# A change to a kernel

A Trainium2 kernel in Tile. Each change is traced through the code before it is run; then its result is given, and at the end why.

## The inputs

From the reference program:

~~~python
D_MODEL = 2048
BATCH = 1
SEQ = 256
DEPTH = 2
N_A_LAYERS = DEPTH // 2
N_B_LAYERS = DEPTH - N_A_LAYERS
NORM_EPS = 1e-6
RWKV_HEAD_SIZE = 64
RWKV_HEADS = D_MODEL // RWKV_HEAD_SIZE
DECAY_LORA = 96
AAA_LORA = 96
MV_LORA = 64
GN_EPS = 64e-5
NSA_HEADS = 16
NSA_GROUPS = 4
NSA_REP = NSA_HEADS // NSA_GROUPS
NSA_HEAD_DIM = D_MODEL // NSA_HEADS
NSA_WIDTH = NSA_HEADS * NSA_HEAD_DIM
KV_WIDTH = NSA_GROUPS * NSA_HEAD_DIM
N_BRANCH = 3
CMP_BLOCK = 32
CMP_STRIDE = 16
CMP_HIDDEN = 256
SEL_BLOCK = 64
SEL_TOP_N = 16
WINDOW = 512
Q_BLOCK = 64
ROPE_DIM = NSA_HEAD_DIM // 4
ROPE_THETA = 500000.0
NEG_INF = -1e30
FORCE_BONUS = 1e4
kernel_name = 'hybrid_rwkv7_nsa_yoco'
_drawn_inputs = setup_inputs
def setup_inputs(seed: int = 0) -> dict:
    key = jax.random.key(seed)
    ks = jax.random.split(key, 32)
    D = D_MODEL
    na, nb = N_A_LAYERS, N_B_LAYERS
    nv = max(na - 1, 0)
    nrm = lambda i, shape, s: jax.random.normal(ks[i], shape, jnp.float32) * s
    return {
        'x': nrm(0, (BATCH, SEQ, D), 1.0),
        'a_norm_g': 1.0 + nrm(1, (na, D), 0.02),
        'a_mu': jax.random.uniform(ks[2], (na, 6, D), jnp.float32),
        'a_w_rkvz': nrm(3, (na, 4, D, D), D ** -0.5),
        'a_w0': jax.random.uniform(ks[4], (na, D), jnp.float32, minval=-6.0, maxval=0.0),
        'a_w1': nrm(5, (na, D, DECAY_LORA), D ** -0.5),
        'a_w2': nrm(6, (na, DECAY_LORA, D), 0.1 * DECAY_LORA ** -0.5),
        'a_a0': nrm(7, (na, D), 0.1),
        'a_a1': nrm(8, (na, D, AAA_LORA), D ** -0.5),
        'a_a2': nrm(9, (na, AAA_LORA, D), 0.1 * AAA_LORA ** -0.5),
        'a_v0': nrm(10, (nv, D), 0.1),
        'a_v1': nrm(11, (nv, D, MV_LORA), D ** -0.5),
        'a_v2': nrm(12, (nv, MV_LORA, D), 0.1 * MV_LORA ** -0.5),
        'a_k_k': 0.85 + nrm(13, (na, D), 0.02),
        'a_k_a': 1.0 + nrm(14, (na, D), 0.02),
        'a_r_k': nrm(15, (na, RWKV_HEADS, RWKV_HEAD_SIZE), 0.1),
        'a_ln_g': 1.0 + nrm(16, (na, D), 0.02),
        'a_ln_b': nrm(17, (na, D), 0.02),
        'a_w_o': nrm(18, (na, D, D), D ** -0.5),
        'kv_norm_g': 1.0 + nrm(19, (D,), 0.02),
        'kv_w': nrm(20, (D, 6 * KV_WIDTH), D ** -0.5),
        'cmp_pe': nrm(21, (2, CMP_BLOCK, NSA_HEAD_DIM), 0.1),
        'cmp_w1': nrm(22, (2, CMP_BLOCK * NSA_HEAD_DIM, CMP_HIDDEN), (CMP_BLOCK * NSA_HEAD_DIM) ** -0.5),
        'cmp_w2': nrm(23, (2, CMP_HIDDEN, NSA_HEAD_DIM), CMP_HIDDEN ** -0.5),
        'b_norm_g': 1.0 + nrm(24, (nb, D), 0.02),
        'b_w_in': nrm(25, (nb, D, 2 * NSA_WIDTH + N_BRANCH * NSA_HEADS), D ** -0.5),
        'b_gate_b': nrm(26, (nb, N_BRANCH * NSA_HEADS), 0.1),
        'b_w_o': nrm(27, (nb, NSA_WIDTH, D), NSA_WIDTH ** -0.5),
        'final_g': 1.0 + nrm(28, (D,), 0.02),
    }
def setup_inputs(seed=0):
    import zlib
    import numpy as np
    out = dict(_drawn_inputs(seed))
    spreads = {}
    factors = {'a_norm_g': 2.949,
     'a_w1': 8.0,
     'a_w2': 8.0,
     'a_a0': 2.905,
     'a_a1': 3.117,
     'a_a2': 3.094,
     'a_k_k': 8.0,
     'a_k_a': 5.961,
     'a_ln_g': 6.762,
     'a_ln_b': 6.572,
     'kv_norm_g': 8.0,
     'cmp_pe': 3.892,
     'b_norm_g': 8.0,
     'b_gate_b': 8.0,
     'final_g': 2.738}
    for name, (base, spread) in spreads.items():
        noise = np.random.default_rng([zlib.crc32(name.encode()), seed]).standard_normal(out[name].shape)
        drawn = base * np.exp(spread * noise) if base else spread * noise
        out[name] = jnp.asarray(drawn.astype(out[name].dtype))
    for name, factor in factors.items():
        out[name] = (out[name] * factor).astype(out[name].dtype)
    return out
~~~

## The kernel

This version passes the check below. Parts that the changes do not touch are left out, as marked.

~~~python
import math
from contextlib import ExitStack
import numpy as np
import concourse.bass as bass
import concourse.tile as tile
from concourse import mybir
from concourse._compat import with_exitstack
F32 = mybir.dt.float32
F32R = mybir.dt.float32r
AF = mybir.ActivationFunctionType
OP = mybir.AluOpType
AX = mybir.AxisListType
PSUM = bass.MemoryType.PSUM
T, D, NK = 256, 2048, 16
LORA = 96
CH = 64
NCH = T // CH
# ... lines 18 to 124 left out
class Weights:
# ... lines 126 to 133 left out
    def add(self, ap, per, queue=True):
# ... lines 135 to 160 left out
    def low(self, n=99):
        while self.due and n:
            n -= 1
            lv, src, hv, eng = self.due.pop(0)
            eng.tensor_tensor(lv, src, hv.bitcast(F32), op=OP.subtract)
    def ensure(self, n):
        while self.split < min(n, len(self.order)):
# ... lines 168 to 177 left out
            eng = self.nc.gpsimd if self.split in self.on_pool else self.nc.vector
            self.nc.scalar.activation(hv, src, AF.Copy)
            self.due.append((lv, src, hv, eng))
# ... lines 181 to 188 left out
def hybrid_kernel(ctx: ExitStack, tc: tile.TileContext, a: dict, out: bass.AP):
    nc = tc.nc
    V, S, G, PE = nc.vector, nc.scalar, nc.gpsimd, nc.tensor
# ... lines 192 to 205 left out
    dram = ctx.enter_context(tc.tile_pool(name="dram", bufs=1, space=bass.MemoryType.DRAM))
# ... lines 207 to 214 left out
            pool.tile([128, 512 if kind == "bank" else 1024], F32, name=f"{kind}{n}", bufs=1)
# ... lines 216 to 224 left out
    vd = dram.tile([NK, 128, T], F32, name="vd")
    zd = dram.tile([NK, 128, T], F32, name="zd")
    def store_heads(d, nb, tt, t, eng):
        for i in range(2):
            dst = bass.AP(tensor=d.tensor, offset=d.offset + 4 * nb * 128 * T + (2 * tt + i) * CH,
                          ap=[[T, 64], [64 * T, 8], [1, 64]])
            eng.dma_start(dst, t[64 * i:64 * i + 64, :].rearrange("p (n d) -> p n d", d=64))
# ... lines 232 to 259 left out
    OSEQ = (("L", 0, 10), ("L", 10, 12), ("R", 0, 12), (1, 0, 12), ("L", 12, 14), ("R", 12, 14), (1, 12, 14), (2, 0, 14),
            ("L", 14, 16), ("R", 14, 16), (1, 14, 16), (2, 14, 16))
# ... lines 262 to 264 left out
    for nb, k0, k1 in OSEQ + ((3, 0, 16),):
        W.queue(ow[nb][k0 // 2:k1 // 2] if nb in ("L", "R") else ow[nb][k0:k1])
# ... lines 267 to 337 left out
    def square(tt, c0, c1, i, eng):
        sl = xt[:, tt, c0:c1]
        if eng is S:
# ... lines 341 to 371 left out
    def turn_x(kp):
        px = accp("tp")
        for tt in range(2):
            for i in range(2):
                PE.transpose(px[:, i * 256 + tt * 128:i * 256 + tt * 128 + 128],
                             xt[:, tt, (2 * kp + i) * 128:(2 * kp + i + 1) * 128], ident)
        return px
# ... lines 379 to 383 left out
    def turn_half(px, tt, kp):
        for i in range(2):
            PE.transpose(px[kp][:, i * 256 + tt * 128:i * 256 + tt * 128 + 128],
# ... lines 387 to 392 left out
        S.activation(sl, sl, AF.Copy, scale=rs[:, tt, 1:2])
    def norm_x(k, px, eng):
        S.activation(xn[:, k, 1:], px, AF.Copy, scale=G_A[:, k:k + 1])
        eng.tensor_tensor(xx[:, k, :], xn[:, k, 0:T], xn[:, k, 1:], op=OP.subtract)
# ... lines 397 to 457 left out
    def prep(kp):
        if kp == 2:
            banks(tp=(6,))
        px = turned_x[kp] if kp < 2 else turn_x(kp)
        for i in range(2) if kp else ():
            k = 2 * kp + i
            sl = px[:, i * 256:i * 256 + 256]
# ... lines 465 to 549 left out
    def store_v(nb, ps):
        for tt in range(2):
            t = ph0.tile([128, 512], F32, name="vst", bufs=2)
            S.activation(t, ps[tt], AF.Copy)
            store_heads(vd, nb, tt, t, nc.sync)
# ... lines 555 to 589 left out
            S.activation(th, ps[tt], AF.Tanh, scale=0.5)
            S.activation(th, th, AF.Copy, scale=0.5, bias=0.5)
            V.tensor_tensor(th, ps[tt], th, op=OP.mult)
            store_heads(zd, nb, tt, th, nc.sync)
    sch.run(phase_v())
    ph0.release()
    banks(acc=(2, 0, 1), la=(3,), rn=(4, 7), ab=(5, 6))
    late = tc.alloc_tile_pool(name="late", bufs=1, side="right")
    kph = tc.alloc_tile_pool(name="kph", bufs=1)
    SPW = 512 + NCH * (CH + 1) + 256 + 256
    spd = dram.tile([16, 128, SPW], F32, name="spd")
    abd = dram.tile([16, 128, T], F32, name="abd")
    abdd = [dram.tile([128, 1024], F32, name=f"abdd{i}") for i in range(2)]
    tnd = [dram.tile([128, 32, 32], F32, name=f"tnd{i}") for i in range(2)]
    yvd = [dram.tile([128, 32, 32], F32, name=f"yvd{i}") for i in range(2)]
    kps, w2 = {}, {}
    kdone, a1done, tdone = set(), set(), set()
    def load_pair(u):
        t = kph.tile([LORA, 2, 256], F32, name="w2s", bufs=2)
        nc.sync.dma_start(t[:, 0, :], a["a_w2"][0][:, u * 256:(u + 1) * 256])
        nc.sync.dma_start(t[:, 1, :], a["a_a2"][0][:, u * 256:(u + 1) * 256])
        w2[u] = t
    c3 = lambda x: x.rearrange("p (c t) -> p c t", c=NCH)
    def stage_k(j):
        PE, V, S, G = Ranked(nc.tensor, "skPE"), Ranked(nc.vector, "skE"), Ranked(nc.scalar, "skE"), Ranked(nc.gpsimd, "skE")
        yield lambda: j in kdone and (j < KLAG or (j - KLAG) in a1done)
        tmp = lambda name, bufs=2: kph.tile([128, T], F32, name=name, bufs=bufs)
        sp = kph.tile([128, SPW], F32, name="sp", bufs=3)
        abs_ = tmp("abs")
        BK = sp[:, 0:512].rearrange("p (c x t) -> p c x t", c=NCH, x=2)
        pp = sp[:, 512:512 + NCH * (CH + 1)].rearrange("p (c t) -> p c t", c=NCH)
        kr = sp[:, SPW - 512:SPW - 256]
        at = sp[:, SPW - 256:]
        w2t = w2[j // 2]
        sc = (j % 2) * 128
        la = accp("la")
        PE.matmul(la[:, :256], w2t[:, 0, sc:sc + 128], hw, start=True, stop=True)
        PE.matmul(la[:, 256:], w2t[:, 1, sc:sc + 128], ha, start=True, stop=True)
        sch.t += 860
        pk = kps.pop(j)
        ksb = tmp("ksb")
        sqk = tmp("t1")
        S.activation(ksb, pk, AF.Copy)
        S.activation(sqk, pk, AF.Square, scale=KK[:, j:j + 1])
        rn = accp("rn")
        for tt in range(2):
            PE.matmul(rn[:, 256 + 2 * tt:258 + 2 * tt], sqk[:, tt * 128:(tt + 1) * 128], C("bo"), start=True, stop=True)
        sch.t += 430
        yield 400.0
        sst = kph.tile([128, 2, 2], F32, name="sst", bufs=2)
        rnt = kph.tile([128, 2, 2], F32, name="rnt", bufs=2)
        thw, tha = tmp("thw"), tmp("tha")
        S.activation(thw, la[:, :256], AF.Tanh, scale=0.5, bias=W0H[:, j:j + 1])
        S.activation(tha, la[:, 256:], AF.Tanh, scale=0.5, bias=A0H[:, j:j + 1])
        V.tensor_scalar(sst, rn[:, 256:260].rearrange("p (a b) -> p a b", a=2), 1e-24, None, op0=OP.max)
        G.tensor_tensor(rnt, sst, half[:, 0:4].rearrange("p (a b) -> p a b", a=2), op=OP.pow)
        S.activation(thw, thw, AF.Copy, scale=0.5, bias=0.5)
        cum = tmp("cum")
        V.tensor_tensor_scan(cum, C("rst"), thw, 0.0, op0=OP.mult, op1=OP.add)
        yield 1000.0
        rnx = tmp("rnx")
        S.activation(rnx.rearrange("p (a b n) -> p a b n", a=2, b=2),
                     rnt[:, :, :, None].to_broadcast([128, 2, 2, 64]), AF.Copy)
        for tt in range(2):
            PE.transpose(rn[:, tt * 128:(tt + 1) * 128], rnx[:, tt * 128:(tt + 1) * 128], ident)
        sch.t += 215
        G.memset(pp[:, :, 0:1], 1.0)
        S.activation(pp[:, :, 1:], c3(cum), AF.Exp, scale=-DECAY)
        pinv = tmp("pinv")
        S.activation(pinv, cum, AF.Exp, scale=DECAY)
        an, f = tmp("an"), tmp("f")
        S.activation(an, tha, AF.Copy, scale=-0.5, bias=-0.5)
        S.activation(f, tha, AF.Identity, scale=KAH[:, j:j + 1], bias=KAM[:, j:j + 1])
        V.tensor_tensor(f, ksb, f, op=OP.mult)
        yield 800.0
        nk = tmp("nk")
        V.scalar_tensor_tensor(nk, ksb, KKN[:, j:j + 1], rn[:, :256], op0=OP.mult, op1=OP.mult)
        V.tensor_tensor(c3(at), c3(nk), pp[:, :, 0:CH], op=OP.mult)
        V.tensor_tensor(an, nk, an, op=OP.mult)
        S.activation(kr, f, AF.Copy, scale=RK[:, j:j + 1])
        yield 600.0
        for h in range(2):
            r = slice(64 * h, 64 * h + 64)
            G.tensor_tensor(BK[r, :, h, :], c3(an)[r], c3(pinv)[r], op=OP.mult)
            G.tensor_tensor(BK[r, :, 1 - h, :], c3(f)[r], c3(pinv)[r], op=OP.mult)
        yield 2500.0
        nc.sync.dma_start(spd[j], sp)
        ab = accp("ab")
        for c in range(NCH):
            for h in range(2):
                r = slice(64 * h, 64 * h + 64)
                PE.matmul(ab[r, c * 64:c * 64 + 64], c3(at)[r, c, :], BK[r, c, h, :], start=True, stop=True)
        sch.t += 700
        S.activation(abs_, ab[:, :256], AF.Copy)
        nc.sync.dma_start(abd[j], abs_)
        for h in range(2):
            for q in range(2):
                r0 = 64 * h + 32 * q
                dst = bass.AP(tensor=abdd[j // 8].tensor, offset=abdd[j // 8].offset + (q * 16 + (j % 8) * 2 + h) * 1024,
                              ap=[[32, 32], [32 * 1024, NCH], [1, 32]])
                nc.sync.dma_start(dst, abs_[r0:r0 + 32, :].rearrange("p (c s) -> p c s", c=NCH)[:, :, 32 * q:32 * q + 32])
        a1done.add(j)
    kacc = []
    def phase_k(j):
        if j % 2 == 0:
            load_pair(j // 2)
            kacc[:] = [accp("acc")]
        o = kacc[0][:, (j % 2) * 256:(j % 2) * 256 + 256]
        yield from cols_block("k", o)
        kps[j] = o
        kdone.add(j)
    def stage_t(b):
        PE, V, S, G = Ranked(nc.tensor, "stE"), Ranked(nc.vector, "stE"), Ranked(nc.scalar, "stE"), Ranked(nc.gpsimd, "stE")
        yield lambda: (8 * b + 7) in a1done and (b == 0 or "scan" in phase_done)
        A = late.tile([128, 32, 32], F32, name="invA", bufs=1)
        Tm = late.tile([128, 32, 32], F32, name="invT", bufs=1)
        M1 = late.tile([128, 16, 16], F32, name="invM", bufs=1)
        M2 = late.tile([128, 16, 16], F32, name="invM2", bufs=1)
        X = late.tile([128, 1024], F32, name="invX", bufs=1)
        nc.sync.dma_start(A.rearrange("p a b -> p (a b)"), abdd[b])
        if not b:
            V.memset(Tm, 0.0)
        if b:
            yield lambda: "inv" in phase_done
            V.memset(Tm, 0.0)
        else:
            yield 500.0
        flat = Tm.rearrange("p a b -> p (a b)")
        V.memset(flat[:, 0::33], 1.0)
        fa = A.rearrange("p a b -> p (a b)")
        V.tensor_copy(flat[:, 32::66], fa[:, 32::66])
        yield 1000.0
        pace = lambda ns: PACE[0] * (ns + 60.0) if b else 1.6 * (ns + 60.0)
        def view(t, r0, c0, n, step, rows, colsn, tr=False):
            base = t[:, r0, c0:c0 + 1]
            ap = [list(base.ap[0]), [step * 33, n], [32, rows], [1, colsn]]
            return bass.AP(tensor=base.tensor, offset=base.offset, ap=ap)
        for lv in (2, 4):
            n = 32 // (2 * lv)
            m1 = M1.rearrange("p a b -> p (a b)")[:, :n * lv * lv].rearrange("p (n i j) -> p n i j", n=n, i=lv)
            m2 = M2.rearrange("p a b -> p (a b)")[:, :n * lv * lv].rearrange("p (n i j) -> p n i j", n=n, i=lv)
            x = X[:, :n * lv * lv].rearrange("p (n i j) -> p n i j", n=n, i=lv)
            sh = [128, n, lv, lv]
            for k in range(lv):
                colA = view(A, lv, k, n, 2 * lv, lv, 1).to_broadcast(sh)
                rowT = view(Tm, k, 0, n, 2 * lv, 1, lv).to_broadcast(sh)
                V.tensor_tensor(m1 if k == 0 else x, colA, rowT, op=OP.mult)
                if k:
                    V.tensor_tensor(m1, m1, x, op=OP.add)
                yield pace((1 if k == 0 else 2) * (1.1 * n * lv * lv + 60.0))
            for k in range(lv):
                colT = view(Tm, lv, lv + k, n, 2 * lv, lv, 1).to_broadcast(sh)
                rowM = m1[:, :, k:k + 1, :].to_broadcast(sh)
                V.tensor_tensor(m2 if k == 0 else x, colT, rowM, op=OP.mult)
                if k:
                    V.tensor_tensor(m2, m2, x, op=OP.add)
                yield pace((1 if k == 0 else 2) * (1.1 * n * lv * lv + 60.0))
            V.tensor_copy(view(Tm, lv, 0, n, 2 * lv, lv, lv), m2)
        def dot(out, aa, bb, ni, nj, kk):
            x = X[:, :ni * nj * kk].rearrange("p (i j k) -> p i j k", i=ni, j=nj)
            m = 2 if b and ni * nj * kk > 512 else 1
            for i0, i1 in [(ni * n // m, ni * (n + 1) // m) for n in range(m)]:
                sh = [128, i1 - i0, nj, kk]
                V.tensor_tensor(x[:, i0:i1], aa[:, i0:i1, None, :].to_broadcast(sh), bb[:, None, :, :].to_broadcast(sh), op=OP.mult)
                if b:
                    yield pace(1.1 * (i1 - i0) * nj * kk)
                V.tensor_reduce(out[:, i0:i1], x[:, i0:i1], axis=AX.X, op=OP.add)
                yield pace(1.2 * (i1 - i0) * nj * kk) if b else pace(2.3 * ni * nj * kk + 60.0)
        TT = M2.rearrange("p a b -> p (a b)")
        M1f = M1.rearrange("p a b -> p (a b)")
        for lv in (8, 16):
            w = lv // 4
            Tt = TT[:, :lv * 16].rearrange("p (j k) -> p j k", k=lv)
            Mt = M1f[:, :lv * lv].rearrange("p (j k) -> p j k", k=lv)
            corner = [2 * lv * g for g in range(32 // (2 * lv))]
# ... lines 765 to 779 left out
        tdone.add(b)
    A10 = T00 = vt = zt = None
    early_pool, z3 = [], []
    R = [slice(0, 64), slice(64, 128)]
    H = lambda x, h: R[h ^ x]
    NU = NK // 2
    Yb, SPL0 = [], []
    inverse = lambda d, u, q: bass.AP(tensor=d.tensor, offset=d.offset + (q * 16 + u) * 1024,
                                      ap=[[32, 32], [32 * 1024, NCH], [1, 32]])
    def load_a(U, which="AT"):
        sch.require(lambda: U // 4 in tdone)
        for x in range(2):
            for h in range(2):
                j, at = 2 * U + x, 64 * (h ^ x) + 32
                if "A" in which:
                    G.dma_start(A10[at:at + 32, x, :, 0:32],
                                abd[j, 64 * h + 32:64 * h + 64, :].rearrange("p (c s) -> p c s", c=NCH)[:, :, 0:32])
                if "T" in which:
                    G.dma_start(T00[64 * h:64 * h + 32, x, :, 0:32], inverse(tnd[U // 4], (j % 8) * 2 + h, 0))
    def load_y(U, eng=G, qs=(1, 0)):
        sch.require(lambda: U // 4 in tdone)
        for q in qs:
            for x in range(2):
                for h in range(2):
                    at = 64 * (h ^ x) + 32 * q
                    eng.dma_start(Yb[U % 2][at:at + 32, x, :, 32 * q:32 * q + 32],
                                inverse(yvd[U // 4], ((2 * U + x) % 8) * 2 + h, q))
    def phase_z3():
        nonlocal A10, T00, vt, zt
        ps = two()
        for k in range(NK):
            yield from rows_step(ps, "z", k, W.get(), 512)
            used.add(("z", k))
            if k == ZHOOK:
                sch.require(lambda: len(a1done) == 16)
                kph.release()
                early = tc.alloc_tile_pool(name="early", bufs=1, side="right", reuse_waits="tile")
                early_pool.append(early)
                one = lambda name, shape: early.tile(shape, F32, name=name)
                SPL0.extend(one(f"spl0{x}", [128, SPW + 256]) for x in range(2))
                A10 = one("a10", [128, 2, NCH, 64])
                Yb.append(one("Yb0", [128, 2, NCH, 64]))
                T00, vt, zt = [one(n, [128, 2, NCH, 64]) for n in ("t00", "vt", "zt")]
                for t in (Yb[0], A10, T00):
                    G.memset(t, 0.0)
        for tt in range(2):
            th = (vt, zt)[tt].rearrange("p x c d -> p (x c d)")
            S.activation(th, ps[tt], AF.Tanh, scale=0.5)
            S.activation(th, th, AF.Copy, scale=0.5, bias=0.5)
            V.tensor_tensor(th, ps[tt], th, op=OP.mult)
            z3.append(th)
    for j in range(16):
        sch.add(stage_k(j))
    for b in range(2):
        sch.add(stage_t(b))
    for nm, i in ZK:
        sch.run((phase_z3() if i == 3 else phase_z(i)) if nm == "z" else phase_k(i))
    phase_done.update(("z", "k"))
    sch.require(lambda: "mixed" in phase_done and len(a1done) == 16)
    ph1.release()
    scan = tc.alloc_tile_pool(name="scan", bufs=1, reuse_waits="tile")
    psum.release()
    psum = open_psum((("bank", 0), ("bank", 1), ("pair", 2), ("pair", 0), ("pair", 1)))
    banks(acc=(0, 1))
    rps = [accp() for _ in range(2)]
    one = lambda name, shape: scan.tile(shape, F32, name=name)
    SPL = [SPL0, [one(f"spl1{x}", [128, SPW + 256]) for x in range(2)]]
    Yb.append(one("Yb1", [128, 2, NCH, 64]))
    UV = [one(f"uv{i}", [128, 2, NCH, 2, 64]) for i in range(2)]
    AMA = [one(f"ama{i}", [128, 2, NCH, 64]) for i in range(2)]
    AMR = [one(f"amr{i}", [128, 2, 2, NCH, 64]) for i in range(2)]
    ARS = [[one(f"ars{i}{x}", [128, 2, NCH - 1, 64]) for x in range(2)] for i in range(2)]
    BKT = [[one(f"bkt{i}{x}", [128, NCH - 1, 2, 64]) for x in range(2)] for i in range(2)]
    mb = one("mb", [128, 2, T])
    ones2 = one("ones2", [128, 2])
    PCH, PBK, OU, GY, GS, AT, XS, STA, SST, NRM = [{} for _ in range(10)]
    mm = dict(stop=True, skip_group_check=True)
    each = [(x, h) for x in range(2) for h in range(2)]
    in_order = ExitStack()
    in_order.enter_context(tc.manual_schedule(engines={e.engine for e in (PE, V, S, G, nc.sync)}))
# ... lines 860 to 868 stand in the diff
                eng.dma_start(UV[U % 2][R[1 - h], x, :, h, :], vd[2 * U + x, R[h], :].rearrange("p (c d) -> p c d", c=NCH))
    gb = one("gb", [128, 2, NK // 2, 64])
    def load_gb(U):
        for x, h in each:
            for i, v in enumerate((a["a_ln_g"][0], a["a_ln_b"][0])):
                src = bass.AP(tensor=v.tensor, offset=v.offset + U * 256 + x * 128 + h * 64, ap=[[0, 64], [256, NK // 4], [1, 64]])
                nc.sync.dma_start(gb[H(x, h), i, x::2], src)
    def load_rows(t, d, U):
        flat = t.rearrange("p x c d -> p x (c d)")
        nc.sync.dma_start(flat[:, 0], d[2 * U])
        for h in range(2):
            nc.sync.dma_start(flat[H(1, h), 1], d[2 * U + 1, R[h]])
    def parts(U, x):
        t = SPL[U % 2][x]
        return (t[:, 0:512].rearrange("p (c x t) -> p c x t", c=NCH, x=2),
                t[:, 512:512 + NCH * (CH + 1)].rearrange("p (c t) -> p c t", c=NCH),
                t[:, SPW - 512:SPW - 256],
                t[:, SPW - 256:].rearrange("p (x c t) -> p x c t", x=2, c=NCH))
    def scale_r(U, x):
        if x == 0:
            PCH[U] = scan.tile([128, 2, NCH], F32, name="pc", bufs=3)
        BK, pp, kr, ar = parts(U, x)
        pr = rps[x][:, 0:256]
        V.tensor_tensor(ar[:, 1], c3(pr), pp[:, :, 1:], op=OP.mult)
        V.tensor_tensor(mb[:, x], pr, kr, op=OP.mult)
        G.tensor_copy(PCH[U][:, x], pp[:, :, CH])
        G.tensor_tensor(ARS[U % 2][x], ar[:, :, 1:, :],
                        pp[:, None, 0:NCH - 1, CH:CH + 1].to_broadcast([128, 2, NCH - 1, CH]), op=OP.mult)
    def prep(step, U):
        if step == "G":
            GY[U] = pair_tile(2).rearrange("p (x c) -> p x c", x=2)
            gp = GY[U][:, :, 0:128].rearrange("p x (c t) -> p x c t", c=NCH)
            for c in range(NCH):
                for x, h in each:
                    PE.matmul(gp[R[h], x, c, :], A10[H(x, h), x, c, :], Yb[U % 2][H(x, h), x, c, 32:64], start=True, **mm)
            gs = scan.tile([128, 2, NCH, 32], F32, name="gs", bufs=1)
            S.activation(gs, gp, AF.Copy)
            GS[U] = gs
            sch.t += 550
        elif step == "Y":
            yp = GY[U][:, :, 128:256].rearrange("p x (c t) -> p x c t", c=NCH)
            for c in range(NCH):
                for x, h in each:
                    PE.matmul(yp[H(x, h), x, c, :], T00[R[h], x, c, :], GS[U][R[h], x, c, :], start=True, **mm)
            for h in range(2):
                lo = slice(64 * h, 64 * h + 32)
                S.activation(Yb[U % 2][lo, :, :, 32:64], yp[lo], AF.Copy)
            sch.t += 550
        elif step[0] == "B":
            x = int(step[1])
            BK = parts(U, x)[0]
            bt = rps[0] if U else PBK[1][:, 512 * x:512 * x + 512]
            for c in range(NCH - 1):
                PE.transpose(bt[:, c * 128:c * 128 + 128], BK[:, c].rearrange("p x t -> p (x t)"), ident)
            S.activation(BKT[U % 2][x], bt[:, :384].rearrange("p (c h k) -> p c h k", c=NCH - 1, h=2), AF.Copy)
            sch.t += 300
        elif step[0] == "A":
            x = int(step[1])
            if x == 0:
                AT[U] = (pair_tile(2), rps[1])
            both, m = AT[U]
            BK, pp, kr, ar = parts(U, x)
            for c in range(NCH):
                o = x * 256 + c * 64
                for e in range(2):
                    for h in range(2):
                        k = h ^ e
                        PE.matmul(both[R[k], h * 512 + o:h * 512 + o + 64], BK[R[h], c, k, :], ar[R[h], 1, c, :], start=True, **mm)
                for h in range(2):
                    PE.matmul(m[R[1 - h], o:o + 64], BK[R[h], c, 1 - h, :], ar[R[h], 0, c, :], start=True, **mm)
            sch.t += 900
        else:
            both, m = AT[U]
            i = int(step[1])
            out, src, mask = ((AMR[U % 2][:, i], both[:, 512 * i:512 * i + 512], "mi") if i < 2 else (AMA[U % 2], m, "mst"))
            V.tensor_tensor(out.rearrange("p x c t -> p (x c) t"), src.rearrange("p (n t) -> p n t", t=64),
                            C(mask)[:, None, :].to_broadcast([128, 2 * NCH, 64]), op=OP.mult)
    def view(U, c0, n):
        return PBK[U].rearrange("p (x c) -> p x c", x=2)[:, :, c0:c0 + n]
# ... lines 948 to 961 stand in the diff
                        PE.matmul(PBK[U][H(x, h), o:o + 2], mb[R[h], x, 64 * i:64 * i + 64], ones2[R[h]], start=False, **mm)
            else:
                for k, o in enumerate((px, O)):
                    for x, h in each:
                        PE.matmul(o[H(x, h), x], ARS[U % 2][x][R[h], k, c - 1, :], st[R[h], x, :], start=False, **mm)
            X = scan.tile([128, 2, 64], F32, name="X", bufs=2)
            S.activation(X, px, AF.Copy)
            XS[U] = X
            sch.t += 350
        elif p == 1:
            for x, h in each:
                PE.matmul(pu[R[h], x], Yb[U % 2][H(x, h), x, c, :], XS[U][H(x, h), x, :], start=False, **mm)
            for h in range(2):
                S.activation(uv[R[h], :, c, h, :], pu[R[h]], AF.Copy)
            sch.t += 200
# ... lines 977 to 984 stand in the diff
                nxt = scan.tile([128, 2, 64], F32, name="S", bufs=3)
                if c == 0:
                    V.tensor_copy(nxt, pS)
                else:
                    V.tensor_tensor(nxt, SST[U][1], pS, op=OP.add)
                dec = None
                if c < NCH - 2:
                    dec = scan.tile([128, 2, 64], F32, name="sP", bufs=2)
                    for x in range(2):
                        S.activation(dec[:, x], nxt[:, x], AF.Copy, scale=PCH[U][:, x, c:c + 1])
                SST[U] = (nxt, dec)
            sch.t += 700
    def stats(U, c):
        if c == 0:
            STA[U] = (scan.tile([128, 2, 4, 6], F32, name="sta", bufs=2), scan.tile([128, 2, 4, 2], F32, name="mv", bufs=2))
        sta = STA[U][0]
        for x in range(2):
            V.bn_stats(sta[:, x, c, :], view(U, 192 + 64 * c, 64)[:, x])
    def finish(U, step, xs=slice(0, 2)):
        sta, mv = STA[U]
        if step == "rg":
            rg = scan.tile([128, 2, 4], F32, name="rg", bufs=2)
            NRM[U] = (rg, scan.tile([128, 2, 4], F32, name="nmr", bufs=2), scan.tile([128, 2, 4], F32, name="bon", bufs=2))
            OU[U] = scan.tile([128, 2, NCH, 64], F32, name="O", bufs=1)
            V.tensor_tensor(mv, sta[:, :, :, 1:3], sta[:, :, :, 4:6], op=OP.add)
            V.tensor_tensor(rg, sta[:, :, :, 1], sta[:, :, :, 4], op=OP.subtract)
            V.scalar_tensor_tensor(rg, rg, 16.0, rg, op0=OP.mult, op1=OP.mult)
            V.tensor_tensor(rg, rg, mv[:, :, :, 1], op=OP.add)
            V.tensor_scalar(rg, rg, 1.0 / 64.0, 64e-5, op0=OP.mult, op1=OP.add)
            G.tensor_tensor(rg, rg, half[:, 0:8].rearrange("p (a b) -> p a b", a=2), op=OP.pow)
            S.activation(NRM[U][2], view(U, 448, 8)[:, :, 0:8:2], AF.Copy)
            return
        rg, nmr, bon = NRM[U]
        O = OU[U]
        wide = lambda i: gb[:, i, 2 * (U % 4) + xs.start:2 * (U % 4) + xs.stop, None, :].to_broadcast([128, xs.stop - xs.start, NCH, 64])
        if step == "nmr":
            V.scalar_tensor_tensor(nmr, mv[:, :, :, 0], -0.5, rg, op0=OP.mult, op1=OP.mult)
        elif step == "v":
            V.tensor_tensor(vt[:, xs], vt[:, xs], bon[:, xs, :, None].to_broadcast([128, xs.stop - xs.start, NCH, 64]), op=OP.mult)
        elif step == "b":
            V.tensor_tensor(vt[:, xs], vt[:, xs], wide(1), op=OP.add)
        elif step == "g":
            V.tensor_tensor(O[:, xs], O[:, xs], wide(0), op=OP.mult)
        elif step == "+":
            V.tensor_tensor(O[:, xs], O[:, xs], vt[:, xs], op=OP.add)
        elif step == "z":
            V.tensor_tensor(O[:, xs], O[:, xs], zt[:, xs], op=OP.mult)
        else:
            for n in range(int(step[0]), int(step[1])):
                x, i = n // 4, n % 4
                S.activation(O[:, x, i, :], view(U, 192 + 64 * i, 64)[:, x], AF.Identity, scale=rg[:, x, i:i + 1], bias=nmr[:, x, i:i + 1])
    def turn_y(U):
        yt = [PBK[U][:, x * 512:x * 512 + 256] for x in range(2)]
        for i in range(NCH):
            for x, h in each:
                r = H(x, h)
                PE.matmul(yt[x][R[h], i * 64:i * 64 + 64], OU[U][r, x, i, :], ident[r, r], start=True, **mm)
        made = [ring("y", 2 * U + x) for x in range(2)]
        for x, (yh, yl) in enumerate(made):
            S.activation(yh, yt[x], AF.Copy)
            mixed[("y", 2 * U + x)] = (yh, yl)
        for x, (yh, yl) in enumerate(made):
            V.tensor_tensor(yl, yt[x], yh.bitcast(F32), op=OP.subtract)
        sch.t += 350
    ops = {}
    def half_step(o, k, wh, wl):
        mh, ml = need(("y", k))
        for tt in range(2):
            ts = slice(tt * 128, tt * 128 + 128)
            oo = o[:, tt * 256:tt * 256 + 256]
            kw = dict(skip_group_check=True)
            PE.matmul(oo, mh[:, ts], wh, start=k == 0 and tt == 0, stop=False, **kw)
            PE.matmul(oo, mh[:, ts], wl, start=False, stop=False, **kw)
            PE.matmul(oo, ml[:, ts], wh, start=False, stop=k == NK - 1, **kw)
            yield 3 * N256
    def o_part(nb, k0, k1):
        if nb not in ops:
            if nb in (1, 2):
                both = pair_tile(4 - 2 * nb)
                ops[nb] = [both[:, 512 * x:512 * x + 512] for x in range(2)]
            elif nb == 3:
                ops[nb] = [accp("acc") for _ in range(2)]
            else:
                ops[nb] = accp("acc")
        if nb in ("L", "R"):
            for k in range(k0, k1, 2):
                wh, wl = W.get()
                for i in range(2):
                    yield from half_step(ops[nb], k + i, wh[:, i, :], wl[:, i, :])
            if nb == "R" and 0 not in ops:
                ops[0] = [[ops[s][:, tt * 256:tt * 256 + 256] for s in "LR"] for tt in range(2)]
            return
        for k in range(k0, k1):
            yield from rows_step(ops[nb], "y", k, W.get(), 512)
    def stream():
        for j in range(NK):
            yield from cols_block("r", rps[j % 2][:, 0:256])
        phase_done.add("r")
        banks(acc=(0, 1))
        for nb, k0, k1 in OSEQ:
            yield from o_part(nb, k0, k1)
    dense = stream()
    budget = [0.0]
    def fill(n):
        budget[0] += 3 * N256 * n
        while budget[0] > 1.0:
            c = next(dense)
            budget[0] -= c
            sch.t += c
            sch.pump()
    W.late = True
    load_spl(0)
# ... lines 1097 to 1103 stand in the diff
    load_a(0, "T")
    load_v(0, G)
    fill(10)
    G.memset(ones2, 1.0)
    G.memset(Yb[1], 0.0)
    load_y(1)
    fill(8)
    load_spl(1)
    fill(8)
    PBK[1] = pair_tile(1)
    for step in PROLOGUE:
        if isinstance(step, int):
            fill(step)
        elif step[0] == "V":
            PACE[0] = 0.0
            for _ in range(int(step[1:])):
                sch.pump()
        elif step[0] == "R":
            scale_r(0, int(step[1]))
        elif step == "I":
            phase_done.add("inv")
            PACE[0] = PACES[0]
        else:
            prep(step, 0)
            if step == "Y":
                load_a(1)
    for tt in range(2):
        store_heads(zd, 3, tt, z3[tt], G)
    for U in range(NU):
        PBK[U] = pair_tile(U % 2)
        P = U - 1
        PACE[0] = PACES[min(U + 1, 3)]
        for v in range(12):
            phase(U, v // 3, v % 3)
            if v % 3 == 2:
                stats(U, v // 3)
            sch.pump()
            if v == 11:
                if U + 2 < NU:
                    load_y(U + 2, qs=(1,))
                finish(U, "rg")
            if v == 0:
# ... lines 1146 to 1152 stand in the diff
            if v == 1 and U + 1 < NU:
                scale_r(U + 1, 0)
            if v == 6 and U + 1 < NU:
                scale_r(U + 1, 1)
            if U:
                for step in NORM.get(v, ()):
                    finish(P, step)
            for step in AUX.get(v, ()):
                if step == "T":
                    if U:
                        turn_y(P)
                elif U + 1 < NU:
                    prep(step, U + 1)
            if v == 9 and U % 4 == 0:
                load_gb(U)
            if v == 8 and U + 2 < NU:
                load_a(U + 2)
            if v == 8:
                load_rows(vt, vd, U)
            if v == 9:
                load_rows(zt, zd, U)
            fill(FILLO if U + 1 == NU else FILLL[v] if U + 2 == NU else FILL[v])
            sch.pump()
    U = NU - 1
    fill(6)
    finish(U, "nmr")
    halves = [slice(x, x + 1) for x in range(2)]
    for x in range(2):
        finish(U, ("04", "48")[x])
        for step in "vbg+z":
            if step == "g":
                fill(4)
            finish(U, step, halves[x])
        fill(3)
    fill(LASTFILL - 20)
    turn_y(U)
    for _ in dense:
        sch.t += _
        sch.pump()
    W.late = False
    in_order.close()
    bp = kvp = xlp = None
    hd = dram.tile([T, D], F32, name="hd")
    def open_kv():
        nonlocal bp, kvp, xlp, ssh, rsh
        scan.release()
        early_pool[0].release()
        late.release()
        bp = ctx.enter_context(tc.tile_pool(name="bp", bufs=1))
        kvp = tc.alloc_tile_pool(name="kvp", bufs=1)
        xlp = tc.alloc_tile_pool(name="xlp", bufs=1, side="right")
        ssh = bp.tile([128, 2, 5], F32, name="ssh")
        G.memset(ssh, 0.0)
        rsh = bp.tile([128, 2, 2], F32, name="rsh")
    ssh = rsh = None
    def rstd(ss, rs, tt):
        V.tensor_reduce(rs[:, tt, 0:1], ss[:, tt, :], axis=AX.X, op=OP.add)
        V.tensor_scalar(rs[:, tt, 0:1], rs[:, tt, 0:1], 1.0 / D, 1e-6, op0=OP.mult, op1=OP.add)
        G.tensor_tensor(rs[:, tt, 1:2], rs[:, tt, 0:1], half[:, 0:1], op=OP.pow)
    def residual(nb, ps):
        xl = xlp.tile([128, 2, 512], F32, name="xl", bufs=3)
        nc.sync.dma_start(xl, a["x"][0][:, nb * 512:(nb + 1) * 512].rearrange("(a p) c -> p a c", p=128))
        for tt in range(2):
            pieces = ps[tt] if isinstance(ps[tt], list) else [ps[tt]]
            n = 512 // len(pieces)
            for i, piece in enumerate(pieces):
                sl = xl[:, tt, i * n:i * n + n]
                V.tensor_tensor(sl, piece, sl, op=OP.add)
            scr = xlp.tile([128, 512], F32, name="scr", bufs=1)
            S.activation(scr, xl[:, tt, :], AF.Square, accum_out=ssh[:, tt, nb:nb + 1])
        nc.sync.dma_start(hd[:, nb * 512:(nb + 1) * 512].rearrange("(a p) c -> p a c", p=128), xl)
        return xl
    def turn_h(nb, xl):
        for kp in range(2):
            pt = accp("tp")
            for i in range(2):
                for tt in range(2):
                    PE.transpose(pt[:, i * 256 + tt * 128:i * 256 + tt * 128 + 128],
                                 xl[:, tt, (2 * kp + i) * 128:(2 * kp + i + 1) * 128], ident)
            sch.t += 430
# ... lines 1233 to 1260 left out
    G.dma_start(gbias, bass.AP(tensor=a["b_gate_b"].tensor, offset=a["b_gate_b"].offset, ap=[[0, 128], [1, 48]]))
# ... lines 1262 to 1265 left out
    def rope(t, g, cos, sin, pool, eng, bufs=2):
# ... lines 1267 to 1271 left out
        eng.tensor_tensor(w[0], x1, cb, op=OP.mult)
        eng.tensor_tensor(w[1], x2, sb, op=OP.mult)
        eng.tensor_tensor(w[2], x2, cb, op=OP.mult)
        eng.tensor_tensor(w[3], x1, sb, op=OP.mult)
        eng.tensor_tensor(x1, w[0], w[1], op=OP.subtract)
        eng.tensor_tensor(x2, w[2], w[3], op=OP.add)
# ... lines 1278 to 1335 left out
    def compress(j, o):
        PE, V, S, G = Ranked(nc.tensor, "cpPE"), Ranked(nc.vector, "cpPE"), Ranked(nc.scalar, "cpPE"), Ranked(nc.gpsimd, "cpPE")
# ... lines 1338 to 1345 left out
        th = kvp.tile([128, 2, 60], F32, name="c3", bufs=1)
        S.activation(hs, p3[:, :, 60:120], AF.Copy)
        V.tensor_tensor(hs, p3[:, :, 0:60], hs, op=OP.add)
        S.activation(th, hs, AF.Tanh, scale=0.5)
# ... lines 1350 to 1377 left out
    at = tc.alloc_tile_pool(name="attn", bufs=1)
    banks(acc=(0, 1, 2), PT=(3, 4), sA=(5,), sB=(6,), PV=(7,))
    banks(**AB)
    gat = at.tile([128, 2, 48], F32, name="gat")
    gate = at.tile([128, 2, HEADS, 3], F32, name="gate")
    rsq = at.tile([128, 2], F32, name="rsq")
    V.tensor_scalar(rsq, rsh[:, :, 1], SCALE, None, op0=OP.mult)
    RST = at.tile([128, T], F32, name="RST")
    pr = accp("PT")
    for tt in range(2):
        rb = at.tile([128, 128], F32, name="rb", bufs=1)
# ... lines 1389 to 1392 left out
    PCS = [at.tile([128, 2, 128], F32R, name=f"pcs{i}") for i in range(4)]
    for t in PCS:
        G.memset(t.bitcast(F32), 0.0)
    def phase_q(n):
# ... lines 1397 to 1402 left out
        t = at.tile([128, 2, 4, 128], F32, name="qt", bufs=QTB)[:, :, :nh, :]
        for tt in range(2):
            S.activation(t[:, tt], ps[tt][:, :128 * nh].rearrange("p (g d) -> p g d", g=nh), AF.Copy, scale=rsq[:, tt:tt + 1])
            if n == 0:
                gl = at.tile([128, 48], F32, name="gl", bufs=2)
# ... lines 1408 to 1413 left out
        rope(t, nh, C("cos"), C("sin"), at, V, RPB)
        sch.require(lambda: HEADS - h0 - used_q[0] <= QB)
        for g in range(nh)[::-1]:
# ... lines 1417 to 1419 left out
            qh = at.tile([128, T], F32R, name="qh", bufs=QB)
            ql = at.tile([128, T], F32R, name="ql", bufs=QB)
# ... lines 1422 to 1424 left out
    def phase_z(h):
# ... lines 1426 to 1428 left out
        z = at.tile([128, T], F32, name="zT", bufs=ZB)
        V.tensor_tensor(z, o, RST, op=OP.mult)
        th = at.tile([128, T], F32, name="zth", bufs=2)
        S.activation(th, z, AF.Tanh, scale=0.5)
        V.scalar_tensor_tensor(z, th, 1.0, z, op0=OP.add, op1=OP.mult)
        zdone[h] = z
    def split_kv(g):
        kh, kl = [at.tile([128, 2, 272], F32R, name=n, bufs=2) for n in ("kh", "kl")]
        S.activation(kh, KT[:, g], AF.Copy)
        V.tensor_tensor(kl, KT[:, g], kh.bitcast(F32), op=OP.subtract)
        vh, vl = [at.tile([128, 2, 2, 128], F32R, name=n, bufs=2) for n in ("vh", "vl")]
# ... lines 1440 to 1443 left out
    def weigh(h):
        PE, V, S, G = Ranked(nc.tensor, "atPE"), Ranked(nc.vector, "atE"), Ranked(nc.scalar, "atE"), Ranked(nc.gpsimd, "atE")
# ... lines 1446 to 1460 left out
        mx = at.tile([128, 2, 3], F32, name="mx", bufs=2)
        sm = at.tile([128, 2, 3], F32, name="sm", bufs=2)
# ... lines 1463 to 1474 left out
        P0 = at.tile([128, 2, 128], F32, name="P0", bufs=PB)
        P1 = at.tile([128, 2, 256], F32, name="P1", bufs=PB)
# ... lines 1477 to 1483 left out
        rc = at.tile([128, 2, 3], F32, name="rc", bufs=2)
# ... lines 1485 to 1498 left out
    def attend(p):
        PE, V, S, G = Ranked(nc.tensor, "atPE"), Ranked(nc.vector, "atE"), Ranked(nc.scalar, "atE"), Ranked(nc.gpsimd, "atE")
# ... lines 1501 to 1507 left out
        def turned(pieces, exact=False):
# ... lines 1509 to 1511 left out
            th = at.tile([128, 512], F32R, name="Th", bufs=TB)
# ... lines 1513 to 1516 left out
            tl = at.tile([128, 512], F32R, name="Tl", bufs=TB)
# ... lines 1518 to 1542 left out
        og = at.tile([128, 2, T], F32, name="og", bufs=OGB)
# ... lines 1544 to 1572 left out
    def open_fin():
        nonlocal fg, h2, fin, h3, ssf
        sch.require(lambda: not sch.bg)
        at.release()
# ... lines 1577 to 1656 left out
~~~

## The check

Each version is built for the chip and then run in the instruction-level simulator with its race detector on. The run must end, and the outputs must be finite and agree with the reference within bounds. A version can fail by a data race, a semaphore race, a deadlock, NaN or inf, wrong values, a read of memory that it has not written, or a refusal by the build. The simulator fills memory that was never written with NaN and refuses most reads of bytes that still belong to an earlier tile. Tile gives a tile its slot at its first write; tiles of one tag take their slots in the order in which the code first writes them, while other ready work may be reordered; a deadlock over slots is found when the kernel is built.

## Change 1, to the kernel above

~~~diff
--- before.py
+++ after.py
@@ -860,9 +860,6 @@
     def load_spl(U):
         for x in range(2):
             nc.sync.dma_start(SPL[U % 2][x][:, :SPW], spd[2 * U + x])
-    def clear_uv(U):
-        for h in range(2):
-            G.memset(UV[U % 2][R[h], :, :, h, :], 0.0)
     def load_v(U, eng=nc.sync):
         for x in range(2):
             for h in range(2):
@@ -948,14 +945,14 @@
     def removal(U, c):
         uv, px = UV[U % 2], view(U, 0, 64)
         for x, h in each:
-            PE.matmul(px[H(x, h), x], AMA[U % 2][:, x, c, :], uv[:, x, c, h, :], start=True, **mm)
+            PE.matmul(px[H(x, h), x], AMA[U % 2][R[1 - h], x, c, :], uv[R[1 - h], x, c, h, :], start=True, **mm)
     def phase(U, c, p):
         uv, px, pu, pS = UV[U % 2], view(U, 0, 64), view(U, 64, 64), view(U, 128, 64)
         O = view(U, 192 + 64 * c, 64)
         st = SST[U][0] if c else None
         if p == 0:
+            removal(U, c)
             if c == 0:
-                removal(U, 0)
                 for i in range(NCH):
                     for x, h in each:
                         o = x * 512 + 448 + 2 * i
@@ -977,8 +974,6 @@
         else:
             for x, h in each:
                 PE.matmul(O[H(x, h), x], AMR[U % 2][:, h, x, c, :], uv[:, x, c, h, :], start=False, **mm)
-            if c < NCH - 1:
-                removal(U, c + 1)
             if c < NCH - 1:
                 for x, h in each:
                     PE.matmul(pS[R[h], x], BKT[U % 2][x][:, c, h, :], uv[:, x, c, h, :], start=False, **mm)
@@ -1097,7 +1092,6 @@
     load_y(0, nc.sync, (0,))
     load_y(0, G, (1,))
     load_a(0, "A")
-    clear_uv(0)
     fill(6)
     phase_done.add("scan")
     sch.pump()
@@ -1146,7 +1140,6 @@
                 if U and U + 1 < NU:
                     load_y(U + 1, qs=(0,))
                 if U + 1 < NU:
-                    clear_uv(U + 1)
                     load_v(U + 1)
                 if U + 2 < NU:
                     load_spl(U + 2)
~~~

### Trace

1. Hunks in order.
- Hunk 1 deletes `clear_uv`, the GpSimd memset of `UV[U % 2][R[h], :, :, h, :]`.
- Hunk 2 narrows both operands of `removal` from 128 partitions to `R[1 - h]`; the output `px[H(x, h), x]` in `PBK[U]` and `start=True` stay.
- Hunk 3 calls `removal(U, c)` at the head of `p == 0` for every `c`.
- Hunk 4 drops `removal(U, c + 1)` from `p == 2`.
- Hunks 5 and 6 drop the calls `clear_uv(0)` and `clear_uv(U + 1)`.

2. Is any byte of `uv` read unwritten? `load_v` writes `UV[..][R[1 - h], x, :, h, :]`, which `removal` now reads alone. Phase `p == 1` writes `uv[R[h], :, c, h, :]` before `p == 2` reads all partitions of `uv[:, x, c, h, :]`, for c = 0 to 3. Both halves are written before each read. The old product multiplied `AMA[R[h]]` by zeros, so the sum is unchanged. Waits lost with the memsets: ScalarE's write at `p == 1` still follows the PE reads of U−2 through tile tracking. Nothing unwritten is read.

3. Written-bits after the move. `PBK[U]` is [128, 1024] fp32, so x = 0 is one bank and x = 1 the next. `px` is columns 0–63, `pu` 64–127, `pS` 128–191, `O` 192+64c, bonus 448–455. The Trainium skill (PSUM — Partial Sum Buffer) states that a first matmul clears the bits of its whole bank on the quadrants written, and that a later one overwrites where the bit is clear.
- c = 0: `removal` clears both banks on all four quadrants (h = 0, 1); bonus, `pu`, `O0`, `pS` overwrite.
- c = 1: the clear now follows `pS` of c = 0. `ARS` adds onto `px` and overwrites `O1`; `pu` overwrites; `AMR` adds onto `O1`; `pS` overwrites.
- c = 3: the same, with no `pS` matmul.
`pS` was already evacuated by `V.tensor_copy(nxt, pS)` or the add, and only bits are cleared. Values hold.

4. Tile positions of the narrowed matmuls. The row tile comes from the operands' start partition, `R[1 - h]`. `each` runs (0,0), (0,1), (1,0), (1,1):
- (0,0): rows 64–127, output `R[0]`, bank x = 0.
- (0,1): rows 0–63, output `R[1]`, bank 0.
- (1,0): rows 64–127, output `R[1]`, bank 1.
- (1,1): rows 0–63, output `R[0]`, bank 1.
Both operands start on the same partition, 0 or 64, and K = M = N = 64 is legal. Within `removal`, the two row tiles sharing a bank write different quadrants.

5. Neighbours on TensorE at c = 0. Directly after `removal` comes `PE.matmul(PBK[U][H(x, h), o:o + 2], mb[R[h], ...], ones2[R[h]], start=False)`.
- (0,0): rows 0–63, output `R[0]`, bank 0. `removal` (0,0) wrote bank 0, partitions 0–63, from rows 64–127.
- The other three pairs match in the same way: same bank, same partitions `H(x, h)`, row tile `R[h]` against `R[1 - h]`.
So two different row tiles of one 64×64 tiling write one bank × quadrant. Before the change `removal` spanned all 128 rows and overlapped the rows of its successor. The same skill page states that different row tiles may not access one bank at once, that software has to synchronise them, and that two such writes into one bank × quadrant raise the collision error.

6. Does anything order them? Tile gives two TensorE instructions queue order only, which does not suffice across row tiles. The Trainium skill (TensorE: Matmul & The Clock Gate) states that matmuls start and end in program order, yet those on distinct row groups run concurrently, starting about 4 ns apart. The bonus matmul's inputs, `mb` and `ones2`, were written long before `removal`, so no wait on them depends on `removal` finishing. `removal` (1,1) and bonus (1,1) lie four instructions apart; (0,0) pairs likewise. No printed line closes this, and it arises at U = 0, c = 0.

7. c = 1 to 3. `ARS[..][R[h], k, c - 1, :]` with `st[R[h], x, :]` accumulates into `px[H(x, h), x]` from rows `R[h]`, on the very columns `removal` just wrote from rows `R[1 - h]`. A wait on VectorE's `nxt` may precede it, but `nxt` does not depend on `removal(U, c)`, so the pair is again unordered. Other readers of the bank (`stats`, the `X` and `uv` copies) are cross-engine and serialised by Tile. `AUX`, `NORM`, `pair_tile` and the scheduler are left out.

8. Weighing. Steps 2 and 3 find no unwritten read and no changed arithmetic; space does not grow. Steps 5 to 7 find TensorE writes from opposite row tiles into one PSUM bank × quadrant with only queue order between them, first at U = 0, c = 0 between `removal` and the bonus matmuls. The forecast is a PSUM bank conflict reported as a data race.

Verdict before the run: it fails with a data race (chance of passing: 27 in 100).

### Result

The version failed with a data race.

~~~text
PsumBankConflict: PSUM bank conflict (core 0): PE WRITE(pair0_5158) and the earlier PE WRITE(pair0_5158) both use PSUM bank 4, partitions 0-31, and nothing orders them: the earlier instruction is PE instruction #2146 and engine PE is only synchronized with PE instructions through #2139. PSUM collision: two Tensor Engine matmuls from different row tiles (stationary operands at SBUF partitions 64 and 0, tiling mode 64x64) write the same PSUM bank quadrant (partitions 0-63 and 0-63) without ordering. The PE array runs different row tiles of one tiling mode concurrently; on trn2 this is NRT error 1004 (PSUM_COLLISION) at 4 or more fp32 columns per matmul and silently wrong sums at 1-2 columns.
Prior Instruction I-5159 :  PE Matmult wait:S[DVE_49]>=618 out=[dt.float32@pair0_5158_set:[[1024, 64], [1, 64]]] in=[dt.float32@uv0_4740_set+65536:[[1024, 64], [1, 64]], dt.float32@ama0_4742_set+32768:[[512, 64], [1, 64]]] start_tensor_calc=True stop_tensor_calc=True tile_size=(64, 64) tile_position=(64, 0) 
Current Instruction I-5163 :  PE Matmult wait:S[Pool_49]>=122 out=[dt.float32@pair0_5158_set+448:[[1024, 64], [1, 2]]] in=[dt.float32@ones2_4755_set:[[2, 64], [1, 2]], dt.float32@mb_4754_set:[[512, 64], [1, 64]]] start_tensor_calc=False stop_tensor_calc=True tile_size=(64, 64) tile_position=(0, 0) 
~~~

## Trying a fix

Step 5 found this pair: I-5159 is `removal` (0,0), rows 64-127, and I-5163 the bonus matmul, rows 0-63, column 448; step 7 found its twin with `ARS`. This repair puts completion waits between opposite row tiles: bonus behind the `X` copy, later removals before `pS`, whose VectorE reader `ARS` awaits.

~~~diff
--- before.py
+++ after.py
@@ -952,10 +952,6 @@
         st = SST[U][0] if c else None
         if p == 0:
-            removal(U, c)
             if c == 0:
-                for i in range(NCH):
-                    for x, h in each:
-                        o = x * 512 + 448 + 2 * i
-                        PE.matmul(PBK[U][H(x, h), o:o + 2], mb[R[h], x, 64 * i:64 * i + 64], ones2[R[h]], start=False, **mm)
+                removal(U, 0)
             else:
                 for k, o in enumerate((px, O)):
@@ -969,4 +965,9 @@
             for x, h in each:
                 PE.matmul(pu[R[h], x], Yb[U % 2][H(x, h), x, c, :], XS[U][H(x, h), x, :], start=False, **mm)
+            if c == 0:
+                for i in range(NCH):
+                    for x, h in each:
+                        o = x * 512 + 448 + 2 * i
+                        PE.matmul(PBK[U][H(x, h), o:o + 2], mb[R[h], x, 64 * i:64 * i + 64], ones2[R[h]], start=False, **mm)
             for h in range(2):
                 S.activation(uv[R[h], :, c, h, :], pu[R[h]], AF.Copy)
@@ -975,4 +976,6 @@
             for x, h in each:
                 PE.matmul(O[H(x, h), x], AMR[U % 2][:, h, x, c, :], uv[:, x, c, h, :], start=False, **mm)
+            if c < NCH - 1:
+                removal(U, c + 1)
             if c < NCH - 1:
                 for x, h in each:
~~~

The `pu` matmuls wait for `X`, hence for `removal`; the bonus follows them, before `scale_r(U + 1, 0)` overwrites `mb`. The `uv` copies wait on that bank, so `AMR` and the next `removal` follow the bonus. `ARS` waits for `nxt`, behind `pS` and `removal`. Bits and sums hold, and no tile grows. The risk is the unwaited step between 64-row `removal` and 128-row `pS` or `AMR`, which are no row tiles of one mode. Chance of passing: 82 in 100.

The patched version passed the check.

The run confirms that the check passes with the bonus matmuls behind the `X` copy and the later `removal` calls before `pS`; the patched version was not run on a chip. It cures the fault with waits that the kernel already had. It gives up the move of `removal` to `p == 0` for c = 1 to 3, and keeps the halved reads and the dropped memsets. Neither hunk group was tested alone. No other printed place needs mending.

## Why change 1 failed

The rule stands in the message and in the Trainium skill (PSUM — Partial Sum Buffer): different row tiles of one tiling mode must not write one bank × quadrant unordered. The original kernel had the same neighbours, but `removal` read all 128 partitions and was no 64x64 row tile.

A chip would be harmed where the writes overlap. That page gives error 1004 at 4 or more columns and wrong sums at 1–2, and this pair mixes 64 and 2 columns (not run).

The trace in hindsight. The forecast was right, and step 5 decided it. The four-instruction distance of step 6 matches I-5159 and I-5163. Step 1 miscounts: the diff prints five hunks, not six, because the narrowing of `removal` and its move to the head of `p == 0` stand in one hunk.

Step 6 rested on Tile adding no PE-to-PE wait, which the message confirms. Step 3 took the shape of `PBK[U]` from left-out `pair_tile`; the row of 1024 in the message confirms it. The second pair of step 7, `removal` against `ARS` at c = 1 to 3, was not reported, since the run stopped at the first; the patched version puts `pS` and its VectorE reader between the two. The halved reads of step 2 gave right values in the patched version. In the patched version `removal` precedes `pS` again.

To carry over. When a matmul's operands are narrowed from 128 partitions to 64 or fewer, it becomes a row tile. Compare its start partition with that of every matmul of the same tiling mode that writes the same PSUM bank × quadrant, whatever the columns. Where the two are different row tiles, a wait, directly or through another engine, or an explicit drain must order them, because queue order on TensorE does not.
